# A change to a kernel

A Trainium2 kernel in raw Bass. Each change is traced through the code before it is run; then its result is given, and at the end why.

## The inputs

From the reference program:

~~~python
D_MODEL = 1024
BATCH = 1
SEQ = 128
DEPTH = 2
DEC_BATCH = 1
DEC_SEQ = 512
PAST_LEN = 128
GRID_W = 64
HEAD_DIM = 64
DIFF_HEADS = 4
DIFF_V_DIM = 2 * HEAD_DIM
MLA_HEADS = 8
MLA_Q_RANK = 256
MLA_KV_RANK = 128
MLA_NOPE_DIM = 64
MLA_ROPE_DIM = 32
MLA_QK_DIM = MLA_NOPE_DIM + MLA_ROPE_DIM
MLA_V_DIM = 64
GQA_HEADS = 8
GQA_KV_HEADS = 2
GQA_REP = GQA_HEADS // GQA_KV_HEADS
D_FF = 2816
CONV_WIDTH = 3
ROPE_BASE = 10000.0
NORM_EPS = 1e-6
Q_BLOCK = 128
N_BRANCH = 3
A_WIDTH = DIFF_HEADS * DIFF_V_DIM
B_WIDTH = MLA_HEADS * MLA_V_DIM
C_WIDTH = GQA_HEADS * HEAD_DIM
IN_SIZES = (2 * DIFF_HEADS * HEAD_DIM,
            2 * DIFF_HEADS * HEAD_DIM,
            DIFF_HEADS * DIFF_V_DIM,
            MLA_Q_RANK,
            MLA_KV_RANK + MLA_ROPE_DIM,
            GQA_HEADS * HEAD_DIM,
            GQA_KV_HEADS * HEAD_DIM,
            GQA_KV_HEADS * HEAD_DIM,
            N_BRANCH * D_MODEL)
IN_COLS = sum(IN_SIZES)
~~~

The reference program's inputs, by name, type and shape:

~~~text
x_prompt: float32 [1, 128, 1024]
x_sample: float32 [1, 512, 1024]
c: float32 [1, 1024]
cache_diff_k: float32 [1, 2, 128, 2, 4, 64]
cache_diff_v: float32 [1, 2, 128, 4, 128]
cache_mla_ckv: float32 [1, 2, 128, 128]
cache_mla_kpe: float32 [1, 2, 128, 32]
cache_gqa_k: float32 [1, 2, 128, 2, 64]
cache_gqa_v: float32 [1, 2, 128, 2, 64]
c_ctx: float32 [1024]
w_ada: float32 [2, 1024, 6144]
b_ada: float32 [2, 6144]
norm_mix: float32 [2, 1024]
w_in: float32 [2, 1024, 5792]
diff_qk_norm: float32 [2, 2, 64]
diff_lambda: float32 [2, 4, 64]
diff_out_norm: float32 [2, 128]
mla_q_norm: float32 [2, 256]
w_mla_q_up: float32 [2, 256, 768]
mla_kv_norm: float32 [2, 128]
w_mla_kv_up: float32 [2, 128, 1024]
mla_qk_norm: float32 [2, 2, 96]
gqa_qk_norm: float32 [2, 2, 64]
w_branch_a: float32 [2, 512, 1024]
w_branch_b: float32 [2, 512, 1024]
w_branch_c: float32 [2, 512, 1024]
w_o: float32 [2, 1024, 1024]
norm_ffn: float32 [2, 1024]
w_up: float32 [2, 1024, 5632]
conv_w: float32 [2, 3, 5632]
conv_b: float32 [2, 5632]
w_down: float32 [2, 2816, 1024]
~~~

## The kernel

This version passes the check below. Parts that the changes do not touch are left out, as marked.

~~~python
import functools
import math
from contextlib import ExitStack
import numpy as np
import concourse.bass as bass
from concourse import mybir
F32 = mybir.dt.float32
F32R = mybir.dt.float32r
ALU = mybir.AluOpType
ACT = mybir.ActivationFunctionType
AX = mybir.AxisListType
ds = bass.ds
P = 128
D, DEPTH, SEQ, DEC, PAST = 1024, 2, 128, 512, 128
HD, NH, VD = 64, 4, 128
QR, KVR, NOPE, ROPE, MH = 256, 128, 64, 32, 8
QK = NOPE + ROPE
# ... lines 18 to 24 left out
NK = KEYS // P
# ... lines 26 to 30 left out
SUB = 1024
# ... lines 32 to 35 left out
G_DQ, G_DK, G_GQ, G_GK, G_MQ, G_MK, G_BQ, G_BKV, G_LC = 0, 64, 128, 192, 256, 352, 448, 704, 832
NGAIN = 834
GATE_SLOTS = 6
ADA_FIRST = 2 * KD
# ... lines 40 to 44 left out
ADA_TAIL = range(5 * KD // 2, 6 * KD // 2)
ADA_NEXT = range(ADA_FIRST // 2 - 3, ADA_FIRST // 2)
# ... lines 47 to 50 left out
Y_BLOCKS = ([(t, 0, 4, b) for t, b in enumerate((2, 3, 6, 7))], [(NT - 1, 0, 4, 2)] + [(t, 4, 3, b) for t, b in enumerate(Y_BANKS)])
# ... lines 52 to 54 left out
def prob_turns(s):
    if s["q"] == 0:
        return [[(0, j * P) for j in range(2 if s["br"] == "A" else 4)]]
    every = [(m, k * P) for m in range(1 if s["br"] == "A" else 2) for k in range(NT)]
    return [every[j:j + 4] for j in range(0, len(every), 4)]
def build_plan():
# ... lines 61 to 64 left out
    at = dict(slot=0, held=None, turned=5, l=0)
    ada_ready = []
    def add(kind, **k):
        plan.append(dict(step=kind, l=at["l"], **k))
# ... lines 69 to 73 left out
    def unit(i):
        src, w, off, last, k = pending[i]
        if src == "mla" and at["held"] is not None:
# ... lines 77 to 87 left out
    def units_ahead():
        for j, (src, w, off, last, k) in enumerate(pending[:8]):
            if src is None:
                continue
            if w is None or any(x[4].get("slot") == (count["unit"] + (count["unit"] % 2 == at["held"])) % 2 for x in pending):
# ... lines 93 to 95 left out
    def prefetch(ahead, splits=True):
        while pending:
            src, w, off, last, k = pending[0]
            whole = w is None
# ... lines 100 to 108 left out
            elif not whole:
                add("split", slot=k["slot"], sub=count["split"] % 2, off=off, width=w, last=last, cols=k.get("cols"))
# ... lines 111 to 115 left out
        add(kind, sub=count["gemm"] % 2, **k)
# ... lines 117 to 134 left out
    def split_behind_ada():
        assert pending[0][0] == "ada" and pending[1][0] is None and count["split"] < count["gemm"] + 2
        src, w, off, last, k = pending.pop(1)
        add("split", slot=k["slot"], sub=count["split"] % 2, off=off, width=w, last=last, cols=k.get("cols"))
# ... lines 139 to 154 left out
    def first_chunk():
# ... lines 156 to 166 left out
        add("spread", first=True)
# ... lines 168 to 174 left out
        for s in range(4):
# ... lines 176 to 187 left out
            gemm("tm", w=512, s=s, first=True, after_norm=True, rest=True)
# ... lines 189 to 202 left out
    def queue_gates(b, first, n):
        for u in range(n):
            queue("gate", [SUB] * 2, col=GATE + b * D + (first + 2 * u) * P, cols=(KD, P))
    def gate_parts(n=4):
        def part(i):
# ... lines 208 to 214 left out
        return [lambda i=i: part(i) for i in range(n)]
    def gate():
        for part in gate_parts(1):
            part()
    def quarter_gates():
        def part(i):
# ... lines 221 to 229 left out
        return [(QUARTER, lambda i=i: part(i)) for i in range(4)]
# ... lines 231 to 235 left out
        it = dict(kind=kind, width=width, groups=groups, gains=gains, rope=rope, tile=tile, bank=tile, **k)
# ... lines 237 to 240 left out
    def turn(it, other):
        at["turned"] = bank = other if at["turned"] == 5 else 5
        add("turn", it=it, bank=bank)
    def turn_cache(b):
        add("turnc", b=b)
        at["turned"] = 5
    def accs(its, late, of=(3, 4)):
        for i, it in enumerate(its):
            for x, at_i in zip(late, of):
                if i == at_i:
                    turn(x, 7)
            add("acc", it=it)
    def chunk(w, first, prev, late=(), cache=None):
        accs(prev, late)
        for s in range(4):
            gemm("tm", w=w, s=s, first=first, after_norm=first and w == 512)
            for it in prev[2 * s:2 * s + 2]:
                add("tick", it=it)
            if s == 2 and prev:
                add("flush")
            if s == 1 and cache is not None:
                turn_cache(cache)
            for it in prev[max(0, 2 * s - 3):2 * s - 1] if s in (1, 2) else ():
                turn(it, 7)
        return prev[3:]
    def finish(its, gates, late=()):
        early = 3 if late else 5
        accs(its[0:early], ())
        for i, it in enumerate(its[0:3 if late else 4]):
            if i == 2 and not late:
                prefetch(2)
            add("tick", it=it)
        gate()
        for it in late:
            turn(it, 7)
        if late:
            accs(its[3:], ())
            add("tick", it=its[3])
        turn(its[0], 4)
        quarters = [part for _ in range(gates - 1) for _, part in quarter_gates()]
        for i, it in enumerate(its[1:]):
            if i == 1:
                add("tick", it=its[4])
                add("flush")
# ... lines 285 to 291 stand in the diff
                seq.append(dict(br=br, p=p - 1, q=0, last=True))
            seq += [dict(br=br, p=p, q=q, last=q == NT - 1) for q in range(1, NT)]
        for i, c in enumerate(seq):
            c.update(n=i, first=i == 0)
        parts = [x for f in fill for x in f()]
        cost = sum(c for c, _ in parts)
        cycles, done = len(seq) + 2, 0.0
# ... lines 299 to 305 stand in the diff
                    step()
# ... lines 307 to 315 stand in the diff
            turn_part(i - 1, 0)
            if br != "A" and i < len(seq):
                add("expo", **seq[i])
            turn_part(i - 1, 1)
            if i >= 2:
                now = prob_turns(seq[i - 1]) if i - 1 < len(seq) else []
                add("values", turned_a=int(len(now) > 0), turned_d=int(len(now) > 1), **seq[i - 2])
# ... lines 323 to 328 stand in the diff
                c, part = parts.pop(0)
                part()
                done += c
        for _, part in parts:
            part()
    def branch(b, front=lambda: None):
        if b:
            add("osplit", b=b)
        if b == 2:
            gate()
        front()
        for k in range(KD // 2):
            if b == 0 and k >= 2 or b == 1 and k == 1:
                gate()
            gemm("branch", b=b, k=k)
            if b < 2 or k < KD // 2 - 1:
                add("merge", b=b, k=k)
            if b == 2 and 0 < k < KD // 2 - 1:
# ... lines 347 to 361 left out
    def head(l, left):
# ... lines 363 to 370 left out
        if l:
            prefetch(1)
            plan.extend(left[:1])
# ... lines 374 to 381 left out
            add("spread", unread=2)
# ... lines 383 to 387 left out
    def mixers(more):
        aq = [item("aq", 512, [(0, 8, HD)], [G_DQ], "h" if t else None, t) for t in range(NT)]
        ak = [item("ak", 512, [(0, 8, HD)], [G_DK], "h" if t else None, t) for t in range(NT)]
        if at["l"]:
            for s in range(4):
# ... lines 393 to 396 left out
                gemm("tm", w=512, s=s, first=True, after_norm=True)
# ... lines 398 to 405 left out
        attention("A", range(NH), [quarter_gates] * 4,
# ... lines 407 to 425 left out
        add("flush")
        for s in range(4):
            gemm("tm", w=BW, s=s, first=True, after_norm=False)
            if s == 0:
                at["turned"] = 4
                turn(cached, 4)
        finish(bq, 2)
        for half in range(2):
# ... lines 434 to 439 left out
            assert slot is not None
            its = [item("up", 4 * QK, [(0, 4, QK)], [G_MK], "r" if t > 1 else None, t, q=False) for t in range(NK)]
            its += [item("up", 4 * QK, [(0, 4, QK)], [G_MQ], "r" if t else None, t, q=True) for t in range(NT)]
            quarters = [part for _, part in quarter_gates() + quarter_gates()]
            for i, it in enumerate(its):
                it["last"] = i == len(its) - 1
                it["slot_raw"] = slot
                it["slot"] = (i + 4) % 5
                it["bank"] = i % 4
                add("upmm", it=it, i=i, half=half)
                add("acc", it=it)
                add("tick", it=it)
                if it["last"]:
                    at["held"] = None
                if i >= 2 and quarters:
                    quarters.pop(0)()
                if i >= 3:
# ... lines 457 to 463 stand in the diff
                for c, w in ((CK, 256), (CQ, 512)):
                    queue_tm(c, w)
                queue_gates(2, 0, 1)
                queue_gates(2, 2, 2)
                queue_branch(2)
# ... lines 469 to 475 stand in the diff
        ck = [item("ck", 256, [(0, 2, HD)], [G_GK], "h" if t else None, t) for t in range(NT)]
        cq = [item("cq", 512, [(0, 8, HD)], [G_GQ], "h" if t else None, t) for t in range(NT)]
        add("cache", b=2)
        turn_cache(2)
        chunk(256, True, [])
        if more:
            add("params", of=at["l"] + 1, bank=5)
        finish(cq, 3, chunk(512, False, ck))
        attention("C", range(NH), [quarter_gates] * 4,
                  {-14: [dict(kind="load_gains", of=at["l"] + 1)], -5: [dict(kind="gains", of=at["l"] + 1)]} if more else {})
        ada_turn()
        assert count["ada"] == (len(ADA_ORDER) if not more else ADA_TAIL[0] - len(ADA_NEXT))
        add("mod", parts=[(1, at["l"])] + [(0, at["l"] + 1)] * more)
        branch(2)
    def fm_steps(kind, width, k):
        odd = count["unit"] % 2
        def unit(s, a, **first):
            out = [dict(step="unit", src=kind, slot=(s + odd) % 2, a=a, of=k["l"], **k)]
            for j in range(2):
                out.append(dict(step="split", l=k["l"], slot=(s + odd) % 2, sub=j, off=j * width, width=width, last=j == 1,
                                cols=(KD, P) if kind == "wo" else None))
                out.append(dict(step=kind, sub=j, s=s, a=a, first=bool(first), **first, **k))
# ... lines 498 to 526 left out
    def fm_units(kind, n, width, before, between=(), lag=0, early=(), behind=(), **k):
# ... lines 528 to 538 left out
        left = fm_left(kind, n, k)
        if kind == "down" and k["ends"]:
            rest[6]["halved"] = left[0]["halved"] = True
            first, second = ([dict(step=x, blocks=b) for x in ("y_turn", "y_copy")] for b in Y_BLOCKS)
            rest = rest[:2] + first[:1] + rest[2:5] + first[1:] + rest[5:6] + second[:1] + rest[6:] + second[1:]
            left.append(dict(step="y_last"))
        plan.extend(rest)
        count["unit"] += n
        return left
    def ffn(l):
        last = [dict(step="merge", l=l, b=2, k=KD // 2 - 1, own=True)]
        last += [dict(step="msplit", l=l, ks=(i, i + 1), later=KD - 2 - i) for i in (KD - 4, KD - 2)]
        left = fm_units("wo", KD // 2, SUB, [], lag=2, early=last, between=[dict(step="zero", l=l, what="wo")], behind=[dict(step="load_tail", l=l)], l=l)
        def step(kind, **k):
            return dict(step=kind, l=l, **k)
# ... lines 554 to 557 left out
        own, next_split = left[:1], [dict(step="split", l=l, slot=(1 + count["unit"]) % 2, sub=0, off=0, width=SUB, last=False, cols=None, early=True)]
        norm2 = stats([0]) + tails("tail", [0]) + stats([1, 2]) + [step("norm", which=1, bank=6, of=3)]
        norm2 += tails("tail", [1, 2]) + [step("diag")] + next_split + [step("spread", which=1, unread=2)]
        norm2 += [step("apply", which=1, ks=range(2), kept=False, later=True)] + tails("tail", [3])
        norm2 += [step("apply", which=1, ks=range(2, KD), kept=False, by_dve=ROUNDED_BY_DVE)] + tails("tail_turn", range(3))
        for f0, nf in FPARTS:
            if f0:
                left = fm_units("up", nf, SUB, left, lag=1, l=l, f0=f0, nf=nf)
                add("zero", what="down")
            else:
                left = first_up(own + norm2, l=l, f0=f0, nf=nf)
            left = fm_units("down", KD, nf // 2 * P, left, lag=2, l=l, f0=f0, nf=nf, squares=f0 > 0 and l + 1 < DEPTH,
                            ends=f0 > 0 and l + 1 == DEPTH)
            if f0 and l + 1 < DEPTH:
                add("load_next", of=l + 1)
        return left
    left = []
    for l in range(DEPTH):
        at["l"] = l
        head(l, left)
        mixers(int(l + 1 < DEPTH))
        left = ffn(l)
    plan.extend(left)
# ... lines 581 to 583 left out
def look_back(plan):
# ... lines 585 to 590 left out
    for s in plan:
# ... lines 592 to 596 left out
        elif k == "unit":
            s["lo_back"] = splits - used[s["slot"]]
            s["after"] = reader.get(s["slot"])
            reader[s["slot"]] = s["src"]
        elif k == "split":
            s["ahead"] = 0 if s.get("early") else splits - gemms
# ... lines 603 to 633 left out
        elif k == "turn":
            s["item_back"] = len(ticks) - 1 - ticks.index(id(s["it"]))
def signals(s):
    k = s["step"]
    it = s.get("it")
# ... lines 639 to 682 left out
    if k == "spread":
# ... lines 684 to 698 left out
    if k == "turnc":
        return dict(t_done=1, t_copied=1)
# ... lines 701 to 704 left out
    if k == "acc":
        out = dict(acc_copied=1)
        if it["tile"] == 0:
            out["ctx_out"] = {"av": 16, "ck": 16, "bq": 32}.get(it["kind"], 0)
# ... lines 709 to 714 left out
    if k == "turn":
        out = dict(t_done=1, t_copied=1)
        if it["tile"] == 0:
            out["ctx_out"] = {"ak": 32, "ck": 16}.get(it["kind"], 0)
# ... lines 719 to 721 left out
    if k == "score":
# ... lines 723 to 727 left out
    if k == "soft":
        if s["q"] == 0:
            return dict(cden_ready=1, crden_done=2 if s["br"] == "A" else 1, p1_done=1 if s["br"] == "A" else 0, p_ready=1)
        return dict(rden_done=2, p_ready=1) if s["br"] == "A" else dict(rden_done=2, p_ready=2)
    if k == "turnp":
# ... lines 733 to 768 left out
def total(plan):
    out = {}
    for s in plan:
        for name, n in (total(s["body"]) if s["step"] == "loop" else signals(s)).items():
            out[name] = out.get(name, 0) + n * (s["n"] if s["step"] == "loop" else 1)
# ... lines 774 to 777 left out
class Count:
    def __init__(self):
        self.n, self.turn, self.per_turn = {}, 0, {}
    def __call__(self, name, more=0):
        v = self.n.get(name, 0) + more + (0 if name in DMA_SEMS else CREDIT)
        if self.per_turn.get(name, 0):
            v = v + self.turn * self.per_turn[name]
        return v
    def past(self, s, times=1):
        for name, n in (total(s["body"]) if s["step"] == "loop" else signals(s)).items():
            self.n[name] = self.n.get(name, 0) + n * times
DMA_SEMS = {"tail_full", "ropes_loaded", "rows_loaded", "gains_loaded", "raw_full0", "raw_full1", "cache_loaded", "ctx_out",
            *(f"ada_full{u}" for u in range(ADA_FIRST // 2))}
def walk(eng, plan, wanted, emit, count):
    for s in plan:
        if s["step"] == "loop":
            if any(x["step"] in wanted for x in s["body"]):
                with eng.Fori(0, s["n"]) as turn:
                    count.turn, count.per_turn = turn, total(s["body"])
# ... lines 797 to 801 left out
                    count.n, count.turn, count.per_turn = before, 0, {}
# ... lines 803 to 819 left out
def program(nc, x_ctx, x_lat, c_lat, cache_dk, cache_dv, cache_ckv, cache_kpe, cache_gk, cache_gv, c_ctx,
# ... lines 821 to 825 left out
    with ctx:
# ... lines 827 to 861 left out
        (stage, tmpq, tmpc, tmps, prob, probT, ohi, olo, nsq, hf, diag, xin) = over(
            [("stage", [P, 5, 512], F32), ("tmpq", [P, 2, 512], F32), ("tmpc", [P, 512], F32), ("tmps", [P, 512], F32)],
            [("prob", [P, 4, T], F32), ("probT", [P, 2, 2 * NT, P], F32)],
            [("ohi", [P, 4, T], F32R), ("olo", [P, 4, T], F32R)],
            [("nsq", [P, 2, T], F32), ("hf", [P, 4, T], F32), ("diag", [P, NT, P], F32)],
            [("xin", [P, NT, D], F32)])
# ... lines 868 to 905 left out
        def cpad(k, at=0):
# ... lines 907 to 920 left out
        def sub_of(x, sub):
            if sub < 2:
                return x[:, sub, :]
            return (first_hi if x is whi else first_lo)[:, (sub - 2) * SUB:(sub - 1) * SUB]
# ... lines 925 to 945 left out
        S = sems
        block = ctx.enter_context(nc.Block())
        @block.sync
        def _(sp):
# ... lines 950 to 957 left out
            if True:
# ... lines 959 to 1006 left out
                def load_unit(s):
# ... lines 1008 to 1011 left out
                    if s.get("after") == "mla":
                        sp.wait_ge(S["up_done"], n("up_done"))
                    elif s.get("after") == "ada":
# ... lines 1015 to 1017 left out
                    u = n.turn * 2 + s["a"]
# ... lines 1019 to 1079 left out
        def _(pe):
# ... lines 1081 to 1093 left out
            if True:
                n = Count()
                def params(s):
                    pe.wait_ge(S["rows_loaded"], n("rows_loaded"))
                    pe.wait_ge(S["nrs_kept"], n("nrs_kept"))
                    pe.wait_ge(S["t_copied"], n("t_copied"))
# ... lines 1100 to 1104 left out
                def pair3_free(scales):
                    bank6_free(scales)
                    pe.wait_ge(S["av_read"], n("av_read"))
                    pe.wait_ge(S["t_copied"], n("t_copied"))
# ... lines 1109 to 1130 left out
                def ada_turn(s):
                    bank6_free()
                    rows_of = ada_rows[:, :] if s["u"] is None else adaw[:, s["u"], 0:2 * P]
# ... lines 1134 to 1138 left out
                def tail(s):
                    i = s["i"]
                    pe.wait_ge(S["tail_full"], n("tail_full"))
                    pe.wait_ge(S["fm_read"], n("fm_read", 0 if i == 2 and not s.get("next") else -2))
                    if i == 3:
                        pe.wait_ge(S["tail_read"], n("tail_read", -2))
                    for k in range(KD):
                        g = 32 * (k % 4)
                        mm = pe.matmul(tail_bank(i, s.get("next"))[g:g + 32, 0:256], cpad(k), tail_unit(i, s.get("next"))[:, k * 256:(k + 1) * 256],
                                       start=k < 4, stop=k >= 4)
                    mm.then_inc(S["tail_summed"], 1)
                def tail_turn(s):
                    after = s["i"] + 1 - len(ADA_NEXT) if s.get("next") else -int(s["i"] < 3)
                    pe.wait_ge(S["tail_read"], n("tail_read", after))
                    pe.wait_ge(S["mod_ready"], n("mod_ready"))
                    if s.get("next"):
                        pe.wait_ge(S["sums_read"], n("sums_read"))
                    for j in range(2):
                        c = TAIL_AT + 4 * s["i"] + 2 * j
                        mm = pe.matmul(bank(5 if s.get("next") else 4)[:, c:c + 2], tail_unit(s["i"], s.get("next"))[:, j * P:(j + 1) * P], add4[:, 0:2],
# ... lines 1159 to 1166 left out
                def stat(s):
# ... lines 1168 to 1172 left out
                    for t in range(NT):
                        src = hf[:, 0, t * P:(t + 1) * P] if s["src"] is None else nsq[:, s["src"], t * P:(t + 1) * P]
# ... lines 1175 to 1178 left out
                def spread(s):
                    pe.wait_ge(S["par_ready"], n("par_ready"))
                    pe.wait_ge(S["pair3_read"], n("pair3_read"))
                    if s.get("first"):
                        pe.wait_ge(S["c_ready"], 1)
                    else:
                        pe.wait_ge(S["tail_read"], n("tail_read", -s["unread"]))
                    spread_rows([(bank(5 if s.get("first") else 6, HALF), 0), (bank(7, HALF), HALF)], diag[:, :, :], ("diag_ready", n("diag_ready")), "bc_done")
# ... lines 1187 to 1212 left out
                def tm(s):
                    sub, w = s["sub"], s["w"]
                    sub_waits(s)
                    if s["first"] and s["after_norm"]:
                        for k in (1,) if s.get("rest") else range(2):
# ... lines 1218 to 1223 left out
                    for t in (4, 0, 1, 2, 3) if s["s"] == 0 and s["first"] else range(NT):
                        if s["s"] == 0:
                            if s["first"]:
# ... lines 1227 to 1240 left out
                def feature_tile(pair, sub, ks, step, off, mh, ml, first=True, last=True, base=0, made=None):
                    for i, kt in enumerate(ks):
# ... lines 1243 to 1245 left out
                        for w, m, a in ((whi, mh, 0), (whi, ml, 1), (wlo, mh, 2)):
                            for out, o in halves(pair):
                                mm = pe.matmul(out, w[:, sub, c], m[:, kt, o:o + HALF],
                                               start=first and i == 0 and a == 0, stop=last and i == len(ks) - 1 and a == 2)
                    return mm
                def gate_part(s):
# ... lines 1252 to 1255 left out
                    return feature_tile(3, s["sub"], ks, P, 0, hhi, hlo, first=ks[0] == 0, last=ks[-1] == KD - 1)
# ... lines 1257 to 1285 left out
                def fm_waits(s, lag):
                    pe.wait_ge(S["fm_read"], n("fm_read", -(s["lag"] if s["first"] else lag)))
                def wo(s):
                    sub_waits(s)
                    if s["first"]:
                        pe.wait_ge(S["pair3_read"], n("pair3_read"))
                    fm_waits(s, 2)
                    feature_tile(2 - 2 * s["s"] + s["sub"], s["sub"], range(KD), P, 0, hhi, hlo,
                                 made="mlo_ready" if s["first"] and s["sub"] == 0 else None).then_inc(S["sub_done"], 1)
# ... lines 1295 to 1316 left out
                def down(s):
                    sub_waits(s)
                    half = s["nf"] // 2
                    if s["first"] and s["sub"] == 0:
                        pe.wait_ge(S["alo_ready"], n("alo_ready", -half))
                    fm_waits(s, 1)
                    if s.get("halved"):
# ... lines 1324 to 1331 left out
                    feature_tile(2 * s["s"], s["sub"], range(s["sub"] * half, (s["sub"] + 1) * half), P, 0, ahi, alo,
                                 first=s["sub"] == 0, last=s["sub"] == 1, base=s["sub"] * half,
                                 made="alo_ready" if s["first"] and s["sub"] else None).then_inc(S["sub_done"], 1)
                def turnc(s):
                    pe.wait_ge(S["cache_loaded"], n("cache_loaded"))
                    pe.wait_ge(S["fm_read"], n("fm_read", -2))
                    pe.wait_ge(S["t_copied"], n("t_copied"))
# ... lines 1339 to 1341 left out
                def turn(s):
                    it = s["it"]
                    src = stage[:, it["slot"], :]
                    pe.wait_ge(S["item_ready"], n("item_ready", -s["item_back"]))
                    pe.wait_ge(S["t_copied"], n("t_copied", -1))
                    if s["bank"] == 5:
                        pe.wait_ge(S["ptd_copied"], n("ptd_copied"))
                    elif s["bank"] == 4:
                        pe.wait_ge(S["acc_copied"], n("acc_copied"))
                        pe.wait_ge(S["pta_copied"], n("pta_copied"))
                    else:
                        pe.wait_ge(S["pair3_read"], n("pair3_read"))
                        pe.wait_ge(S["av_read"], n("av_read"))
                    for i, (c, w) in enumerate(turn_parts(it)):
                        mm = pe.transpose(bank(s["bank"])[0:w, i * P:(i + 1) * P], src[:, c:c + w], ident[:, :])
                    mm.then_inc(S["t_done"], 1)
                def upmm(s):
                    it, i = s["it"], s["i"]
                    slot = it["slot_raw"]
                    if i == 0:
                        pe.wait_ge(S[f"raw_full{slot}"], n(f"raw_full{slot}"))
                        pe.wait_ge(S["t_copied"], n("t_copied"))
# ... lines 1364 to 1376 left out
                def score_views(br, p, m):
                    rows = slice(m * HD, (m + 1) * HD)
                    if br == "A":
                        return qA[rows, p, :], kA[rows, p, :]
                    if br == "B":
# ... lines 1382 to 1384 left out
                def score(s):
                    q, br, p = s["q"], s["br"], s["p"]
                    if s["first"]:
                        pe.wait_ge(S["t_copied"], n("t_copied"))
# ... lines 1389 to 1391 left out
                    if s["turned"]:
                        pe.wait_ge(S["t_copied"], n("t_copied"))
                    pe.wait_ge(S["exp_done"], n("exp_done", -int(br == "B" and q > 0)))
                    pe.wait_ge(S["csub_ready"], n("csub_ready"))
                    if q == 0:
                        for i in range(2):
                            for m in range(2):
                                qt, kt = score_views(br, p + i, m)
                                mm = pe.matmul(bank(2 * m)[:, i * P:(i + 1) * P], qt[:, 0:P], kt[:, 0:P],
                                               start=True, stop=True)
                        mm.then_inc(S["cscore_done"], 1)
                        return
                    steps = [(m, j) for j in range(2) for m in range(2)]
                    if br == "B":
                        steps.sort()
                    for m, j in steps:
                        qt, kt = score_views(br, p, m)
                        out, c = halves(m)[j]
                        if br == "B" and m and not j:
                            pe.wait_ge(S["exp_done"], n("exp_done"))
                        mm = pe.matmul(out, qt[:, q * P:(q + 1) * P], kt[:, SEQ + c:SEQ + c + HALF], start=True, stop=True)
                        if j:
                            mm.then_inc(S[f"score{m}_done"], 1)
                def turnp(s):
                    j, bk = s["j"], 5 if s["j"] == 1 else 4
# ... lines 1417 to 1423 stand in the diff
                        src = prob[:, slot + m, c:c + P]
                        mm = pe.transpose(bank(bk)[:, i * P:(i + 1) * P], src, ident[:, :])
                    mm.then_inc(S["pt_done"], 1)
                def values(s):
                    p, q, br = s["p"], s["q"], s["br"]
                    if s["n"] == 0:
                        pe.wait_ge(S["pair3_read"], n("pair3_read"))
                    pe.wait_ge(S["pta_copied"], n("pta_copied", -s["turned_a"]))
                    pe.wait_ge(S["ptd_copied"], n("ptd_copied", -s["turned_d"]))
                    pe.wait_ge(S["av_read"], n("av_read"))
                    def v(p, m, k):
                        if br == "A":
                            return vA[:, k, p * VD:(p + 1) * VD]
                        return vB[:, k, (2 * p + m) % 4, :] if br == "B" else vC[:, k, m * 64:(m + 1) * 64]
                    turned = probT[:, s["n"] % 2, :, :]
                    ms, w = range(2), 64
                    if br == "A":
                        for i in range(2 if q == 0 else 1):
                            out = bank(7)[:, i * P:(i + 1) * P] if q == 0 else bank(7)[:, (q - 1) * P:q * P]
                            ks = (0,) if q == 0 else range(1, NT + 1)
                            for k in ks:
                                mm = pe.matmul(out, turned[:, i if q == 0 else k - 1, :], v(p + i, 0, k),
                                               start=k == ks[0], stop=k == ks[-1])
                    elif q == 0:
                        for i in range(2):
                            for m in ms:
                                mm = pe.matmul(bank(7)[m * w:(m + 1) * w, i * P:(i + 1) * P], v(p + i, m, 0),
                                               turned[:, 2 * m + i, :], start=True, stop=True)
                    else:
                        for k in range(NT):
                            for m in ms:
                                mm = pe.matmul(bank(7)[m * w:(m + 1) * w, (q - 1) * P:q * P], v(p, m, k + 1),
                                               turned[:, m * NT + k, :], start=k == 0, stop=k == NT - 1)
# ... lines 1457 to 1467 left out
                def y_turn(s):
                    pe.wait_ge(S["fm_read"], n("fm_read"))
                    for t, f, w, b in s["blocks"]:
                        if s["blocks"] is Y_BLOCKS[1] and b in (2, 3, 6, 7):
# ... lines 1472 to 1483 left out
                do = dict(y_turn=y_turn, y_last=y_last, params=params, tail=tail, tail_turn=tail_turn, ada=ada, ada_turn=ada_turn, stat=stat, spread=spread, tm=tm, tm_part=tm_part, up_both=up_both, gate_part=gate_part, gate_quarter=gate_quarter, gate=gate, branch=branch, wo=wo, up=up, down=down,
                          turnc=turnc, turn=turn, upmm=upmm, score=score, turnp=turnp, values=values, oturn=oturn)
                walk(pe, PLAN, do, lambda s: do[s["step"]](s), n)
        @block.scalar
        def _(act):
# ... lines 1489 to 1500 left out
            if True:
# ... lines 1502 to 1513 left out
                def tail(s):
                    act.wait_ge(S["tail_summed"], n("tail_summed", 1))
                    act.activation(tail_unit(s["i"], s.get("next"))[:, 0:256], tail_bank(s["i"], s.get("next"))[:, 0:256], ACT.Copy).then_inc(S["tail_read"], 1)
# ... lines 1517 to 1520 left out
                def wo_out(s):
                    for j in range(2):
                        squares((n.turn * 2 + s["a"]) * 2 + j, j, j)
                def down_out(s):
                    if s["squares"]:
                        squares(n.turn * 2 + s["a"], s["s"], 0)
                def apply(s):
                    w = s["which"]
                    act.wait_ge(S["mod_ready"], n("mod_ready"))
                    for i, k in enumerate(s["ks"]):
# ... lines 1531 to 1542 left out
                        if k in s.get("by_dve", ()):
                            continue
                        act.wait_ge(S["hf_ready"], n("hf_ready", i + 1))
                        if k - 1 in s.get("by_dve", ()):
# ... lines 1547 to 1555 left out
                def acc(s):
# ... lines 1557 to 1559 left out
                    if t == 0 and n.n.get("ctx_out"):
# ... lines 1561 to 1621 left out
                def turn(s):
                    it = s["it"]
                    kind, t, k = it["kind"], it["tile"], key_tile(it)
                    act.wait_ge(S["t_done"], n("t_done", 1))
                    turned = bank(s["bank"]).rearrange("p (i c) -> p i c", c=P)
                    q, k = slice(t * P, (t + 1) * P), slice(k * P, (k + 1) * P)
                    if kind == "bq":
                        act.activation(bqT[:, :, q], turned[:, 0:2, :], ACT.Copy)
                        act.activation(ckvT[:, k], turned[:, 2, :], ACT.Copy).then_inc(S["t_copied"], 1)
                    else:
                        out = {"aq": lambda: qA[:, :, q], "ak": lambda: kA[:, :, k], "cq": lambda: qC[:, :, q],
                               "ck": lambda: kC[:, k], "bc": lambda: ckvT[:, k],
                               "up": lambda: (qB[0:QK, :, q] if it.get("q") else kB[0:QK, :, k])}[kind]()
                        src = {"ck": turned[:, 0, :], "bc": turned[:, 0, :], "up": turned[0:QK, :, :]}.get(kind, turned)
                        act.activation(out, src, ACT.Copy).then_inc(S["t_copied"], 1)
                    if t == 0 and kind == "ak":
                        by_head = stage[:, it["slot"], :].rearrange("p (h m d) -> p h m d", h=NH, m=2)
                        for m in range(2):
                            act.dma_start(new_dk[0, s["l"]:s["l"] + 1, :, m].rearrange("l p h d -> p (l h) d"), by_head[:, :, m, :])\
                               .then_inc(S["ctx_out"], 16)
                    if t == 0 and kind == "ck":
                        act.dma_start(new_gk[0, s["l"]:s["l"] + 1].rearrange("l p h d -> p (l h d)"), stage[:, it["slot"], 0:P])\
                           .then_inc(S["ctx_out"], 16)
                def turnc(s):
                    act.wait_ge(S["t_done"], n("t_done", 1))
                    if s["b"] == 0:
                        act.activation(kA[:, :, P:2 * P], bank(5).rearrange("p (i c) -> p i c", c=P), ACT.Copy)\
                           .then_inc(S["t_copied"], 1)
                    else:
                        act.activation(kC[:, P:2 * P], bank(5, P), ACT.Copy).then_inc(S["t_copied"], 1)
# ... lines 1652 to 1665 left out
                def expo(s):
                    slot = s["n"] % 2 * 2
                    if s["first"]:
# ... lines 1669 to 1673 left out
                    for m in range(2):
                        act.wait_ge(S["max_ready"], n("max_ready", m - 1))
                        at = slice(slot + m, slot + m + 1)
                        sums = oden[:, m, s["p"], s["q"]:s["q"] + 1] if s["br"] == "A" else den[:, at]
                        act.activation(prob[:, slot + m, :], run(m), ACT.Exp, bias=negmax[:, at], accum_out=sums)\
                           .then_inc(S["exp_done"], 1)
                def turnp(s):
# ... lines 1681 to 1729 left out
                def up_out(s):
                    u = n.turn * 2 + s["a"] + s["f0"]
# ... lines 1732 to 1738 left out
                def up_out2(s):
# ... lines 1740 to 1742 left out
                    act.activation(ahi[:, ds(n.turn * 2 + s["a"], 1), :], va[:, s["s"], :].unsqueeze(1), ACT.Copy)\
# ... lines 1744 to 1753 left out
                do = dict(y_copy=y_copy, y_last=y_last, params=params, tail=tail, gains=gains_, warm=warm, norm=norm, wo_out=wo_out, down_out=down_out, apply=apply, split=split, acc=acc, tick=tick, turn=turn, turnc=turnc, gate=gate, gate_quarter=gate_quarter, expo=expo,
                          turnp=turnp, osq=osq, oturn=oturn, osplit=osplit, msplit=msplit, up_out=up_out,
# ... lines 1756 to 1758 left out
        def _(dve):
# ... lines 1760 to 1766 left out
            if True:
# ... lines 1768 to 1788 left out
                def modulation(s):
                    parts = s["parts"]
                    ends = ((0, 2 * ADA_NEXT[0]), (ADA_FIRST, 2 * ADA_TAIL[0]))
                    dve.wait_ge(S["ada_done"], n("ada_done"))
                    for part, of in parts:
                        a, b = ends[part]
                        c = ADA_AT + (0 if part or not of else 2 * (2 * ADA_TAIL[0] - ADA_FIRST))
# ... lines 1796 to 1798 left out
                    for part, of in parts:
                        g, t = ((P_NM, KD), (P_NF, 4 * KD))[part]
                        m = min(KD, ends[part][1] - t)
                        dve.scalar_tensor_tensor(out=scale[:, of, part, 0:m, :], in0=mod[:, of, t:t + m, :], scalar=1.0,
# ... lines 1803 to 1821 left out
                def mod_pair(s):
# ... lines 1823 to 1825 left out
                    for part in range(2):
                        t = KD * part + 2 * j
# ... lines 1828 to 1840 left out
                def ada_row(s):
                    dve.wait_ge(S["ada_summed"], n("ada_summed"))
                    if s["u"] is not None:
# ... lines 1844 to 1874 left out
                def apply(s):
# ... lines 1876 to 1885 left out
                    for i, k in enumerate(ks):
# ... lines 1887 to 1892 left out
                        to_correct.append((k, n("hf_ready", i + 1), n("hhi_ready", i + 1), k in s.get("by_dve", ())))
                        if not s["which"] and len(to_correct) > 2:
                            correct(*to_correct.pop(0))
                    while to_correct and not s.get("later"):
# ... lines 1897 to 1902 left out
                def finish():
                    if to_finish:
                        it, gained, cos, sin = to_finish.pop()
                        r0, half, x, cs, tc, ts = rope_views(it)
                        dve.wait_ge(S["ropes_loaded"], 32)
                        dve.wait_ge(S["gained"], gained)
                        dve.tensor_tensor(tc, x, cs[0], ALU.mult).then_inc(S["cos_done"], 1)
                        dve.wait_ge(S["cos_done"], cos)
                        dve.wait_ge(S["sin_ready"], sin)
                        dve.tensor_tensor(x, tc, ts, ALU.add).then_inc(S["item_ready"], 1)
                def apply_norm():
                    if to_norm:
                        it, at = to_norm.pop()
                        par, st = it["par"], stage[:, it["slot"], :]
                        dve.wait_ge(S["rstd_ready"], at["rstd_ready"])
                        h0 = 0
                        if few_heads(it):
                            for g, (c, nh, dh) in zip(it["gains"], it["groups"]):
                                for h in range(nh):
                                    x = st[:, c + h * dh:c + (h + 1) * dh]
                                    ins = dve.scalar_tensor_tensor(out=x, in0=x, scalar=rstd[:, par, h0 + h:h0 + h + 1],
                                                                   in1=gains[:, g:g + dh], op0=ALU.mult, op1=ALU.mult)
                                h0 += nh
                            ins.then_inc(S["gained" if it["rope"] else "item_ready"], 1)
                            if it["rope"]:
                                to_finish.append((it, at["gained"], at["cos_done"], at["sin_ready"]))
                            return
                        for c, nh, dh in it["groups"]:
                            x = st[:, c:c + nh * dh].rearrange("p (h d) -> p h d", h=nh)
                            ins = dve.tensor_tensor(x, x, rstd[:, par, h0:h0 + nh].unsqueeze(2).to_broadcast([P, nh, dh]), ALU.mult)
                            h0 += nh
                        ins.then_inc(S["xh_ready"], 1)
                        dve.wait_ge(S["xh_ready"], at["xh_ready"])
                        for g, (c, nh, dh) in zip(it["gains"], it["groups"]):
                            x = st[:, c:c + nh * dh].rearrange("p (h d) -> p h d", h=nh)
                            ins = dve.tensor_tensor(x, x, gains[:, g:g + dh].unsqueeze(1).to_broadcast([P, nh, dh]), ALU.mult)
                        ins.then_inc(S["gained" if it["rope"] else "item_ready"], 1)
                        if it["rope"]:
                            to_finish.append((it, at["gained"], at["cos_done"], at["sin_ready"]))
                def tick(s):
                    it = s["it"]
                    par = it["par"]
                    dve.wait_ge(S["sqr_done"], n("sqr_done", 1))
                    h0 = 0
                    for c, nh, dh in it["groups"]:
                        dve.tensor_reduce(ssum[:, par, h0:h0 + nh], tmpq[:, par, c:c + nh * dh].rearrange("p (h d) -> p h d", h=nh),
                                          AX.X, ALU.add).then_inc(S["ss_ready"], 1)
                        h0 += nh
                    dve.wait_ge(S["ss_ready"], n("ss_ready", len(it["groups"])))
                    h0 = 0
                    for c, nh, dh in it["groups"]:
                        dve.tensor_scalar(smean[:, par, h0:h0 + nh], ssum[:, par, h0:h0 + nh], 1.0 / dh, EPS,
                                          ALU.mult, ALU.add).then_inc(S["ms_done"], 1)
                        h0 += nh
                    finish()
# ... lines 1958 to 1966 stand in the diff
                        four = ps[:, 0:4 * 512].rearrange("p (m x) -> p m x", m=2)[:, :, 0:2 * P].rearrange("p m (i c) -> p m i c", c=P)
                        dve.wait_ge(S["cscore_done"], n("cscore_done", 1))
                        dve.tensor_reduce(cmax[:, :].rearrange("p (m i) -> p m i", m=2), four, AX.X, ALU.max).then_inc(S["cmax_ready"], 1)
                        dve.wait_ge(S["cmax_ready"], n("cmax_ready", 1))
                        most = cmax[:, :].rearrange("p (m i) -> p m i", m=2).unsqueeze(3).to_broadcast([P, 2, 2, P])
                        dve.tensor_tensor(prob[:, slot, 0:4 * P].rearrange("p (m i c) -> p m i c", m=2, c=P), four, most, ALU.subtract).then_inc(S["csub_ready"], 1)
                        return
                    for m in range(2):
                        dve.wait_ge(S[f"score{m}_done"], n(f"score{m}_done", 1))
                        dve.tensor_reduce(negmax[:, slot + m:slot + m + 1], run(m), AX.X, ALU.max, negate=True)\
                           .then_inc(S["max_ready"], 1)
                def soft(s):
                    a = s["n"] % 2 * 2
                    if s["q"] == 0:
                        four = prob[:, a, 0:4 * P].rearrange("p (j c) -> p j c", c=P)
                        dve.wait_ge(S["cexp_done"], n("cexp_done"))
                        if s["br"] == "A":
# ... lines 1984 to 2003 left out
                    if s["br"] == "A":
# ... lines 2005 to 2020 left out
                def turnp(s):
# ... lines 2022 to 2027 left out
                def values(s):
                    if not s["last"]:
                        return
                    p, to = s["p"], oS if s["br"] == "A" else oT
# ... lines 2032 to 2060 left out
                def merge(s):
                    dve.wait_ge(S["sub_done"], n("sub_done"))
                    dve.wait_ge(S["pair3_read"], n("pair3_read"))
                    if s.get("own"):
                        dve.wait_ge(S["mg_ready"], n("mg_ready"))
                    for j in range(2):
# ... lines 2067 to 2070 left out
                        if s.get("own"):
# ... lines 2072 to 2102 left out
                def wo_out(s):
                    dve.wait_ge(S["sub_done"], n("sub_done"))
                    for j in range(2):
                        residual((n.turn * 2 + s["a"]) * 2 + j, 2 - 2 * s["s"] + j, 2 * KD, s["l"])
                def down_out(s):
                    if s.get("halved"):
                        f = n.turn * 2 + s["a"]
# ... lines 2110 to 2118 left out
                    residual(n.turn * 2 + s["a"], 2 * s["s"], 5 * KD, s["l"])
                def up_out(s):
                    u = n.turn * 2 + s["a"] + s["f0"]
# ... lines 2122 to 2136 left out
                def up_out2(s):
                    if not s.get("own"):
# ... lines 2139 to 2145 left out
                    u = ds(n.turn * 2 + s["a"], 1)
# ... lines 2147 to 2152 left out
                do = dict(y_last=y_last, up_out2=up_out2, gains=gains_, ada_row=ada_row, tail_mod=tail_mod, next_mod=next_mod, mod=modulation, mod_pair=mod_pair, keep=keep, norm=norm, diag=diagonal, xn=xn, apply=apply, split=split, tick=tick, flush=flush, score=score,
                          soft=soft, turnp=turnp, values=values, ostat=ostat, osplit=osplit, merge=merge,
# ... lines 2155 to 2158 left out
        def _(pool):
# ... lines 2160 to 2169 left out
            if True:
# ... lines 2171 to 2175 left out
                def sine():
                    if to_turn:
                        it, gained, used = to_turn.pop()
                        pool.wait_ge(S["ropes_loaded"], 32)
                        pool.wait_ge(S["gained"], gained)
                        pool.wait_ge(S["item_ready"], used)
                        r0, half, x, cs, tc, ts = rope_views(it)
                        sn = cs[1]
                        pool.tensor_tensor(ts[:, :, 0:half], x[:, :, half:], sn[:, :, 0:half], ALU.mult)
                        pool.tensor_tensor(ts[:, :, half:], x[:, :, 0:half], sn[:, :, half:], ALU.mult).then_inc(S["sin_ready"], 1)
                def tick(s):
                    it = s["it"]
                    par, heads = it["par"], sum(g[1] for g in it["groups"])
                    pool.wait_ge(S["ms_done"], n("ms_done", len(it["groups"])))
                    pool.tensor_tensor(rstd[:, par, 0:heads], smean[:, par, 0:heads], mhalf[:, 0:heads], ALU.pow)\
                        .then_inc(S["rstd_ready"], 1)
                    sine()
# ... lines 2193 to 2199 stand in the diff
                def merge(s):
                    if s["b"] and not s.get("own"):
                        for j in range(2):
                            i = 2 * s["k"] + j
                            pool.wait_ge(S["fm_read"], n("fm_read", j + 1))
                            pool.tensor_tensor(merged[:, i, :], merged[:, i, :], gate_slot(s["b"], i), ALU.add)\
                                .then_inc(S["mg_ready"], 1)
                def up_out2(s):
                    if s.get("own"):
                        return
                    pool.wait_ge(S["fm_read"], n("fm_read"))
                    pool.wait_ge(S["silu_done"], n("silu_done", 1))
                    a = va[:, s["s"], :]
                    pool.tensor_tensor(a, a, vg[:, s["s"], :], ALU.mult).then_inc(S["prod_ready"], 1)
                    pool.wait_ge(S["ahi_ready"], n("ahi_ready", 1))
                    u = ds(n.turn * 2 + s["a"], 1)
                    pool.tensor_tensor(alo[:, u, :], a.unsqueeze(1), ahi[:, u, :].bitcast(F32), ALU.subtract)\
                        .then_inc(S["alo_ready"], 1)
                do = dict(norm=norm, tick=tick, flush=flush, ostat=ostat, merge=merge, up_out2=up_out2)
# ... lines 2219 to 2254 left out
~~~

## The check

Each version is built for the chip and then run in the instruction-level simulator with its race detector on. The run must end, and the outputs must be finite and agree with the reference within bounds. A version can fail by a data race, a semaphore race, a deadlock, NaN or inf, wrong values, a read of memory that it has not written, or a refusal by the build. The simulator fills memory that was never written with NaN and refuses most reads of bytes that still belong to an earlier tile.

## Change 1, to the kernel above

~~~diff
--- before.py
+++ after.py
@@ -285,7 +285,7 @@
             for part in quarters[i * (gates - 1):(i + 1) * (gates - 1)]:
                 part()
             turn(it, 4)
-    def attention(br, pairs, fill, hooks={}, left=(), spread=2, ends=()):
+    def attention(br, pairs, fill, hooks={}, left=(), last_left=0, spread=2, ends=()):
         seq = []
         for i, p in enumerate(pairs):
             if i % 2:
@@ -299,7 +299,8 @@
         filled = len(seq) + spread
         def turn_part(c, j):
             if 0 <= c < len(seq) and j < len(prob_turns(seq[c])):
-                add("turnp", j=j, **seq[c])
+                other_bank = left and at["turned"] != (5 if j == 1 else 4)
+                add("turnp", j=j, unread=int(bool(other_bank)), **seq[c])
         for i in range(cycles):
             for step in hooks.get(i - len(seq), ()):
                 if callable(step):
@@ -307,9 +308,13 @@
                 else:
                     add(**step)
             if i < len(seq):
-                add("score", turned=bool(left) and i in (1, 2), **seq[i])
-            if i == 0:
-                for step in left:
+                add("score", turned=bool(left) and i in (1, 3), **seq[i])
+            if i == 0 and left:
+                for step in left[:last_left]:
+                    step()
+                add("flush", part=1)
+            if i == 1:
+                for step in left[last_left:]:
                     step()
             if br == "A" and i < len(seq):
                 add("expo", **seq[i])
@@ -323,6 +328,8 @@
             turn_part(i - 1, 2)
             if i < len(seq):
                 add("soft", **seq[i])
+            if i == 0 and left:
+                add("flush", part=2)
             for _, part in ends[{0: slice(0, 2), 1: slice(2, 3)}.get(i - len(seq) + 1, slice(0))]:
                 part()
             while parts and done < cost * (i + 1) / filled:
@@ -457,7 +464,7 @@
                     turn(its[i - 3], 4)
                 if i == 8:
                     prefetch(2)
-            add("flush")
+            add("flush", part=0)
             ada()
             if half:
                 queue_branch(1)
@@ -469,7 +476,7 @@
             ends = quarter_gates()
             attention("B", range(2 * half, 2 * half + 2), [ada_steps] * (4 + (3 - half) * more) + [split_steps] * half,
                       spread=-half, ends=ends if half else (),
-                      left=[lambda it=it: turn(it, 4) for it in its[-3:]])
+                      left=[lambda it=it: turn(it, 4) for it in its[-3:]], last_left=2)
         branch(1, ends[3][1])
         if more:
             add("load_params", of=at["l"] + 1)
@@ -1417,7 +1424,7 @@
                     if j == 0:
                         pe.wait_ge(S["p_ready"], n("p_ready"))
                     if s["first"]:
-                        pe.wait_ge(S["t_copied"], n("t_copied"))
+                        pe.wait_ge(S["t_copied"], n("t_copied", -s["unread"]))
                     pe.wait_ge(*((S["ptd_copied"], n("ptd_copied")) if j == 1 else (S["pta_copied"], n("pta_copied"))))
                     for i, (m, c) in enumerate(prob_turns(s)[j]):
                         slot = s["n"] % 2 * 2
@@ -1958,9 +1965,13 @@
                     apply_norm()
                     to_norm.append((it, {x: n(x, 1) for x in ("rstd_ready", "xh_ready", "gained", "cos_done", "sin_ready")}))
                 def flush(s):
-                    finish()
-                    apply_norm()
-                    finish()
+                    part = s.get("part")
+                    if part != 1:
+                        finish()
+                    if part in (None, 1):
+                        apply_norm()
+                    if part is None:
+                        finish()
                 def score(s):
                     slot = s["n"] % 2 * 2
                     if s["q"] == 0:
@@ -2193,7 +2204,8 @@
                     if it["rope"]:
                         to_turn.append((it, n("gained", 1), n("item_ready")))
                 def flush(s):
-                    sine()
+                    if s.get("part") in (None, 1):
+                        sine()
                 def ostat(s):
                     pool.wait_ge(S["omean_ready"], n("omean_ready", 1))
                     pool.tensor_tensor(orstd[:, :], omean[:, :], mhalf[:, :], ALU.pow).then_inc(S["ors_ready"], 1)
~~~

### Trace

1. Hunks in order.
- `attention` gains `last_left=0`, placed before `spread`.
- `turn_part` adds `unread` to `turnp` steps (banks 4 and 5, semaphore `t_copied`).
- Cycle 0 runs `left[:last_left]` and `flush part=1`. Cycle 1 runs the rest of `left`. Waits marked `turned` move from cycles (1, 2) to (1, 3).
- `flush part=2` follows the `soft` of cycle 0.
- The flush after the "up" loop becomes `part=0`.
- Branch B passes `last_left=2`.
- PE `turnp` waits for `n("t_copied", -s["unread"])`.
- DVE `flush` splits into finish / `apply_norm` / finish. Pool `flush` runs `sine` only for `None` and 1.

2. Geometry. `for t in (4, 0, 1, 2, 3)` in `tm` gives five token tiles, so NT = 5 (128 + 512 = 640 tokens). Keys add the 128 past rows, so NK = 6. The line that defines these is left out, but T = 640 also makes `prob` [P,4,640] exactly 2560 floats, the size of `stage` [P,5,512]. `its` then has 11 items: keys 0 to 5, and q tiles 0 to 4 as items 6 to 10. The loop turns `its[i - 3]` for i = 3..10, which is items 0 to 7. `left` holds items 8, 9, 10, the q tiles 2, 3, 4.

3. Is each q tile turned before its score? `seq` starts with q = 1, 2, 3, 4, then q = 0, then 1..4. Score 0 needs tile 1 (item 7), covered by the `first` wait on `t_copied`. Score 1 needs tile 2 (item 8) and waits, with the count including items 8 and 9. Score 2 needs tile 3 (item 9), already covered by that wait, because the PE takes its waits in order. Score 3 needs tile 4 (item 10), turned in cycle 1, and i = 3 has the wait. Score 4 (q = 0) needs tile 0, and later scores reuse covered tiles. The move to (1, 3) matches the data.

4. Do the split flushes leave the same pending lists? After tick 10 the DVE holds `to_finish` = [9] and `to_norm` = [10], and Pool holds `to_turn` = [10]. Part 0 finishes 9. Part 1 norms 10 and pushes it to `to_finish`, while Pool runs `sine` for 10. Part 2 finishes 10. Each happens once, and the lists are empty before the next half. The wait numbers were captured at the tick, `{x: n(x, 1) for x in (...)}`, so moving the work does not change them. The `item_ready` target of a turn uses `item_back`, which is 2, 1 and 0 for items 8, 9, 10, with no tick in between. Completion order is still 8, 9, 10.

5. Does an engine wait on itself through the new order?
- DVE: finish 9, maxima of score 0, norm 10, soft 0, finish 10, maxima of score 1.
- PE: score 0, turns 8 and 9, then the fill of cycle 0, score 1, turn 10, `turnp` parts of n = 0.
- ACT: copies 8 and 9, expo 0, copy 10, expo 1.
- Turn 9 needs finish 9, which comes before any score work on DVE. Expo 0 needs the maxima of score 0. Soft 0 needs expo 0. Finish 10 needs soft 0 on the queue plus `sin_ready`, and Pool's `sine` needs `gained` from part 1 and `item_ready` for items up to 9, besides `ropes_loaded`. Turn 10 needs finish 10. Copy 10 then releases expo 1, and the maxima of score 1 follow finish 10.
- The chain has no return edge in the printed lines. The waits under `if s["first"]` in `expo` are left out. One on the full `item_ready` count would close a cycle; nothing printed shows it.

6. Does expo 0 overwrite a live stage slot? With `it["slot"] = (i + 4) % 5`, items 8, 9, 10 sit in slots 2, 3, 4, which is floats 1024..1407, 1536..1919 and 2048..2431 for width 384. Expo 0 writes `prob` slots 0 and 1, floats 0..1279. That overlaps item 8 only, and ACT has passed `t_done` for turn 8 before expo 0. Item 10 lies in `prob` slot 3, floats 1920..2559, written first by expo 1. ACT's copy of item 10 waits for `t_done` ahead of expo 1 in the same queue. DVE's late norm and rope of item 10 therefore touch bytes of `stage` that no `prob` write touches in cycle 0.

7. Does `probT` hit the rope scratch? `probT` begins where `tmpq` begins if `over` packs each list in order. `probT[:, 0]` is relative floats 0..1279, covering `tmpq` (0..1023) and the first 256 of `tmpc`. `tmps` starts at 1536, inside `probT[:, 1]`. The writes for n = 0 come in cycle 1, after `pt_done` from PE transposes that stand behind turn 10. Turn 10 waited for `item_ready` of finish 10, the last user of `tmpc` and `tmps`. The writes for n = 1 come later still. Those accesses are ordered by that chain.

8. Banks 4 and 5. Could `unread` drop a wait that a bank needs? `turn` alternates between 4 and 5, so item 9 and item 10 use different banks. In cycle 1 `at["turned"]` names item 10's bank. If it is 5, `turnp` j = 0 and j = 2 on bank 4 wait for all but the last copy, thus through item 9, while j = 1 on bank 5 waits for all. If it is 4, the roles swap. Bank granularity is the safe unit, since the Trainium skill's PSUM page says two engines on one bank and quadrant collide while different banks do not. With empty `left` the expression gives `int(bool(()))` = 0, the old wait.

9. Fill between turns 9 and 10. The fill of cycle 0, one ada step, now comes before turn 10. The passing schedule already interleaves this same fill with `turnp` on banks 4 and 5, and `ada_turn` waits in `bank6_free()` for bank 6. Turn 10 itself waits for `t_copied` less 1 (through item 8, the previous user of its bank), plus `ptd_copied`, or `acc_copied` and `pta_copied`.

10. Could ACT's write of `qB` tile 4 meet score 1? Score 1 reads tile 2, and the copy writes `qB[0:QK, :, q]` for tile 4 only. For half 1, earlier scores precede the transposes on PE; the Trainium skill states that matmuls complete in program order, and `t_done` follows them.

11. Signature: the visible calls for B and C pass `spread`, `ends` and `left` by keyword or not at all, so inserting `last_left` shifts nothing there. The tail of the A call is left out.

12. Forecast. No printed line yields a fault. The riskiest new access is the late norm and rope of item 10 in stage slot 4 beside `prob`. It is closed by ACT's `act.wait_ge(S["t_done"], n("t_done", 1))` ahead of expo 1, and by the `item_ready` wait of turn 10. The remaining doubt is the hidden `first` waits of `expo`, which could turn into a hang. A pass is the likelier result.

Verdict before the run: it passes the check (chance of passing: 83 in 100).

### Result

The version passed the check. It also gave the right result on a Trainium2 chip.

## Why change 1 passed

A near version failed with a data race:

~~~text
RaceCondition: Single-core race (core 0)
READ(stage) without proper synchronization with prior op WRITE(prob) which is Activation instruction #279, but this READ is only synchronized with Activation instructions through #277.
Prior Instruction I-16090 : ACT Activation wait:S[max_ready]>=40 out=[dt.float32@prob_set+1920:[[2560, 128], [1, 640]], dt.float32@den_set+3:[[4, 128], [1, 1]]] in=[dt.float32@ps_set+1216:[[4096, 128], [1, 640]], dt.float32@negmax_set+3:[[4, 128], [1, 1]], 1, 0] func=ActivationFunctionType.Exp  update:S[exp_done]++1
[cut]
~~~

From that version to this one:

~~~diff
--- before.py
+++ after.py
@@ -300,5 +300,6 @@
         def turn_part(c, j):
             if 0 <= c < len(seq) and j < len(prob_turns(seq[c])):
-                add("turnp", j=j, **seq[c])
+                other_bank = left and at["turned"] != (5 if j == 1 else 4)
+                add("turnp", j=j, unread=int(bool(other_bank)), **seq[c])
         for i in range(cycles):
             for step in hooks.get(i - len(seq), ()):
@@ -313,4 +314,7 @@
                     step()
                 add("flush", part=1)
+            if i == 1:
+                for step in left[last_left:]:
+                    step()
             if br == "A" and i < len(seq):
                 add("expo", **seq[i])
@@ -327,7 +331,4 @@
             if i == 0 and left:
                 add("flush", part=2)
-            if i == 1:
-                for step in left[last_left:]:
-                    step()
             for _, part in ends[{0: slice(0, 2), 1: slice(2, 3)}.get(i - len(seq) + 1, slice(0))]:
                 part()
@@ -1423,6 +1424,6 @@
                     if j == 0:
                         pe.wait_ge(S["p_ready"], n("p_ready"))
-                    if s["n"] < 2:
-                        pe.wait_ge(S["t_copied"], n("t_copied"))
+                    if s["first"]:
+                        pe.wait_ge(S["t_copied"], n("t_copied", -s["unread"]))
                     pe.wait_ge(*((S["ptd_copied"], n("ptd_copied")) if j == 1 else (S["pta_copied"], n("pta_copied"))))
                     for i, (m, c) in enumerate(prob_turns(s)[j]):
~~~

The change delays item 10, the last query tile, whose stage bytes `prob` also uses. `(i + 4) % 5` puts it in slot 4: floats 2048 to 2431. `expo` for n = 1 writes `prob` slots 2 and 3, and slot 3 is floats 1920 to 2559.

The near version ran `left[last_left:]` after the `soft` of cycle 1, so that `expo` was queued first. Its message names a write at `prob_set+1920` with `den_set+3`, an m = 1 write of an odd n, against a READ(stage) ordered only through Activation #277, not #279. The reader is not named. It is likely the PE transpose of item 10.

Here the turn stands before `expo`. ACT first meets `act.wait_ge(S["t_done"], n("t_done", 1))`, which PE raises after its transposes have read stage, and only then writes slot 3. That write-after-read rule comes from the code's queue order and the message.

The earlier turn also precedes `turnp` of n = 0. `-s["unread"]` lets a part on the other bank skip copy 10, while a part on item 10's bank waits for all. Narrowing the wait to `first` loses nothing, because PE takes waits in queue order and n = 0 has parts on both banks.

The trace in hindsight. The forecast was right. Steps 6 and 12 decided it: they placed item 10 in `prob` slot 3 and closed the access with the `t_done` wait ahead of expo 1, the order the near version lacked. Recounted: items 8 to 10 left over, slots 2, 3, 4, and the `turned` waits at cycles 1 and 3. Step 8's bank cases hold for either value of `at["turned"]`.

Steps 2, 5, 7 and 11 rest partly on left-out lines: the token constants, the `first` waits of `expo`, the packing by `over` and the `turnp` copies, and the rest of the branch A call. The run settles step 5's doubt: no hang arose from those hidden waits. The chip's right result is reported separately.

To carry over. When a transpose of a staged tile is delayed into a loop whose results overlay the staging buffer, find the first write to that tile's bytes and check that the writing engine waits for the transpose before it.
